# Filter-network sine layers: argument reduction in turns, with the latent and context columns handed over separately between the vector, scalar and tensor engines

A Trainium2 kernel in raw Bass, reviewed for correctness before it was run.

## The reference

~~~python
import math, functools
import jax, jax.numpy as jnp
from jax import lax
import numpy as np
D_MODEL = 1024
BATCH = 1
SEQ = 128
DEPTH = 1
DEC_BATCH = 1
DEC_SEQ = 512
PAST_LEN = 128
GRID_W = 64
H_ATT = 8
HEAD_DIM = 64
D_ATT = H_ATT * HEAD_DIM
D_HYENA = 512
D_MIX = D_ATT + D_HYENA
D_IN = 3 * D_ATT + 3 * D_HYENA
NA_ROWS = 8
NA_COLS = 16
Q_BLOCK = 128
SHORT_CONV = 3
FILTER_BANDS = 16
EMB_DIM = 1 + 2 * FILTER_BANDS
FILTER_FF = 64
DECAY_TARGET = 1e-2
FAST_DECAY_PCT = 0.3
SLOW_DECAY_PCT = 1.5
MIN_DECAY = math.log(DECAY_TARGET) / SLOW_DECAY_PCT
MAX_DECAY = math.log(DECAY_TARGET) / FAST_DECAY_PCT
N_GROUPS = 4
EXPERTS_PER_GROUP = 4
N_EXPERTS = N_GROUPS * EXPERTS_PER_GROUP
TOP_K = 2
D_EXPERT = 512
N_MOD = 6
EPS = 1e-6
NEG_INF = -1e30
kernel_name = "hybrid_na_hyena_hmoe_diffusion_step"
f32 = jnp.float32
def rms_norm(x, g):
    xf = x.astype(f32)
    y = xf * lax.rsqrt(jnp.mean(xf * xf, axis=-1, keepdims=True) + EPS)
    return (y * g.astype(f32)).astype(x.dtype)
def ada_mod(cond, w, b):
    m = jax.nn.silu(cond) @ w + b
    m = m.reshape(cond.shape[0], N_MOD, 1, D_MODEL)
    return tuple(m[:, i] for i in range(N_MOD))
def split_projection(proj):
    B, L, _ = proj.shape
    q, k, v, hy = jnp.split(proj, [D_ATT, 2 * D_ATT, 3 * D_ATT], axis=-1)
    shp = (B, L, H_ATT, HEAD_DIM)
    return q.reshape(shp), k.reshape(shp), v.reshape(shp), hy
def context_attention(q, k, v):
    B, S, H, Dh = q.shape
    nb = S // Q_BLOCK
    qb = (q * (Dh ** -0.5)).reshape(B, nb, Q_BLOCK, H, Dh).transpose(1, 0, 2, 3, 4)
    def block(qi):
        s = jnp.einsum('bqhd,bkhd->bhqk', qi, k).astype(f32)
        p = jax.nn.softmax(s, axis=-1).astype(v.dtype)
        return jnp.einsum('bhqk,bkhd->bqhd', p, v)
    o = lax.map(block, qb)
    return o.transpose(1, 0, 2, 3, 4).reshape(B, S, H * Dh)
def neighbourhood_attention(q, k, v, k_ctx, v_ctx, rpb):
    B, L, H, Dh = q.shape
    rows = L // GRID_W
    kh = min(NA_ROWS, rows)
    r = np.arange(rows)
    rs = np.clip(r - kh // 2, 0, rows - kh)
    row_idx = rs[:, None] + np.arange(kh)[None, :]
    col = np.arange(GRID_W)
    cs = np.clip(col - NA_COLS // 2, 0, GRID_W - NA_COLS)
    col_mask = (col[None, :] >= cs[:, None]) & (col[None, :] < cs[:, None] + NA_COLS)
    dr = row_idx - r[:, None] + NA_ROWS - 1
    dc = np.clip(col[None, :] - col[:, None] + NA_COLS - 1, 0, 2 * NA_COLS - 2)
    qg = (q * (Dh ** -0.5)).reshape(B, rows, GRID_W, H, Dh)
    kg = k.reshape(B, rows, GRID_W, H, Dh)[:, row_idx]
    vg = v.reshape(B, rows, GRID_W, H, Dh)[:, row_idx]
    s_lat = jnp.einsum('brqhd,brkwhd->bhrqkw', qg, kg).astype(f32)
    bias = rpb[:, dr[:, None, :, None], dc[None, :, None, :]].astype(f32)
    s_lat = jnp.where(col_mask[:, None, :], s_lat + bias[None], NEG_INF)
    s_ctx = jnp.einsum('brqhd,bchd->bhrqc', qg, k_ctx).astype(f32)
    nk = kh * GRID_W
    s = jnp.concatenate([s_lat.reshape(B, H, rows, GRID_W, nk), s_ctx], axis=-1)
    p = jax.nn.softmax(s, axis=-1).astype(v.dtype)
    p_lat = p[..., :nk].reshape(B, H, rows, GRID_W, kh, GRID_W)
    p_ctx = p[..., nk:]
    o = (jnp.einsum('bhrqkw,brkwhd->brqhd', p_lat, vg)
         + jnp.einsum('bhrqc,bchd->brqhd', p_ctx, v_ctx))
    return o.reshape(B, L, H * Dh)
def short_conv(u, w, b):
    L = u.shape[1]
    pad = SHORT_CONV // 2
    up = jnp.pad(u, ((0, 0), (pad, pad), (0, 0)))
    y = b
    for j in range(SHORT_CONV):
        y = y + up[:, j:j + L] * w[j]
    return y
def hyena_filters(L, w1, b1, w2, b2, w3, freq):
    t = jnp.linspace(0.0, 1.0, L, dtype=f32)[:, None]
    w = 2.0 * math.pi * jnp.arange(L, dtype=f32)[:, None] / L
    fb = jnp.linspace(1e-4, FILTER_BANDS - 1, FILTER_BANDS, dtype=f32)[None, :]
    z = jnp.concatenate([t, jnp.cos(fb * w), -jnp.sin(fb * w)], axis=-1)
    fr = freq.astype(f32)
    h = jnp.sin(fr * (z @ w1.astype(f32) + b1.astype(f32)))
    h = jnp.sin(fr * (h @ w2.astype(f32) + b2.astype(f32)))
    h = h @ w3.astype(f32)
    deltas = jnp.abs(jnp.linspace(MIN_DECAY, MAX_DECAY, D_HYENA, dtype=f32))
    decay = jnp.exp(-t * deltas[None, :])
    return h[:, :D_HYENA] * decay, h[:, D_HYENA:] * decay
def bidirectional_long_conv(u, h_fwd, h_bwd):
    L = u.shape[1]
    n = 2 * L
    two_sided = jnp.concatenate([h_fwd, jnp.zeros((1, D_HYENA), f32), h_bwd[1:][::-1]], axis=0)
    U = jnp.fft.rfft(u, n=n, axis=1)
    K = jnp.fft.rfft(two_sided, n=n, axis=0)
    return jnp.fft.irfft(U * K[None], n=n, axis=1)[:, :L]
def hyena_mixer(hy, lp):
    L = hy.shape[1]
    uc = short_conv(hy, lp['conv_w'], lp['conv_b'])
    x0, x1, v = jnp.split(uc, 3, axis=-1)
    z = (v * x1).astype(f32)
    h_fwd, h_bwd = hyena_filters(L, lp['filt_w1'], lp['filt_b1'], lp['filt_w2'],
                                 lp['filt_b2'], lp['filt_w3'], lp['filt_freq'])
    y = bidirectional_long_conv(z, h_fwd, h_bwd) + z * lp['hyena_skip'].astype(f32)
    return (y * x0.astype(f32)).astype(hy.dtype)
def hier_moe(h, lp):
    B, L, D = h.shape
    xt = h.reshape(B * L, D)
    g_prob = jax.nn.softmax((xt @ lp['router_grp_w']).astype(f32) + lp['router_grp_b'].astype(f32), axis=-1)
    g_idx = jnp.argmax(g_prob, axis=-1)
    g_w = jnp.take_along_axis(g_prob, g_idx[:, None], axis=-1)
    e_logit = ((xt @ lp['router_exp_w']).astype(f32) + lp['router_exp_b'].astype(f32))
    e_logit = e_logit.reshape(-1, N_GROUPS, EXPERTS_PER_GROUP)
    e_logit = jnp.take_along_axis(e_logit, g_idx[:, None, None], axis=1)[:, 0]
    e_prob = jax.nn.softmax(e_logit, axis=-1)
    top_w, top_i = lax.top_k(e_prob, TOP_K)
    top_w = top_w / jnp.sum(top_w, axis=-1, keepdims=True)
    expert_id = g_idx[:, None] * EXPERTS_PER_GROUP + top_i
    combine = jnp.sum(jax.nn.one_hot(expert_id, N_EXPERTS, dtype=f32) * (g_w * top_w)[..., None], axis=1)
    hid = jax.nn.silu(jnp.einsum('td,edf->tef', xt, lp['w_gate'])) * jnp.einsum('td,edf->tef', xt, lp['w_up'])
    hid = hid * combine[..., None].astype(hid.dtype)
    out = jnp.einsum('tef,efd->td', hid, lp['w_down'])
    return out.reshape(B, L, D)
def trunk_layer(x, cond, lp, attend):
    sh1, sc1, gt1, sh2, sc2, gt2 = ada_mod(cond, lp['w_ada'], lp['b_ada'])
    h = rms_norm(x, lp['norm1_g']) * (1.0 + sc1) + sh1
    q, k, v, hy = split_projection(h @ lp['w_in'])
    att = attend(q, k, v)
    hyo = hyena_mixer(hy, lp)
    merged = jnp.concatenate([rms_norm(att, lp['gnorm_att']), rms_norm(hyo, lp['gnorm_hyena'])], axis=-1)
    x = x + gt1 * (merged @ lp['w_out'])
    h2 = rms_norm(x, lp['norm2_g']) * (1.0 + sc2) + sh2
    x = x + gt2 * hier_moe(h2, lp)
    return x, k, v
def setup_inputs(seed: int = 0) -> dict:
    key = jax.random.key(seed)
    ks = jax.random.split(key, 40)
    nrm = lambda k, shape, s: jax.random.normal(k, shape, f32) * s
    return {
        'x_prompt': nrm(ks[0], (BATCH, SEQ, D_MODEL), 1.0),
        'x_sample': nrm(ks[1], (DEC_BATCH, DEC_SEQ, D_MODEL), 1.0),
        'cache_k': nrm(ks[2], (DEC_BATCH, DEPTH, PAST_LEN, H_ATT, HEAD_DIM), 1.0),
        'cache_v': nrm(ks[3], (DEC_BATCH, DEPTH, PAST_LEN, H_ATT, HEAD_DIM), 1.0),
        'c': nrm(ks[4], (DEC_BATCH, D_MODEL), 1.0),
        'c_ctx': nrm(ks[5], (D_MODEL,), 1.0),
        'w_ada': nrm(ks[6], (DEPTH, D_MODEL, N_MOD * D_MODEL), 0.5 * D_MODEL ** -0.5),
        'b_ada': nrm(ks[7], (DEPTH, N_MOD * D_MODEL), 0.05),
        'norm1_g': 1.0 + nrm(ks[8], (DEPTH, D_MODEL), 0.02),
        'w_in': nrm(ks[9], (DEPTH, D_MODEL, D_IN), D_MODEL ** -0.5),
        'rpb': nrm(ks[10], (DEPTH, H_ATT, 2 * NA_ROWS - 1, 2 * NA_COLS - 1), 0.5),
        'conv_w': nrm(ks[11], (DEPTH, SHORT_CONV, 3 * D_HYENA), SHORT_CONV ** -0.5),
        'conv_b': nrm(ks[12], (DEPTH, 3 * D_HYENA), 0.02),
        'filt_w1': nrm(ks[13], (DEPTH, EMB_DIM, FILTER_FF), EMB_DIM ** -0.5),
        'filt_b1': nrm(ks[14], (DEPTH, FILTER_FF), 0.02),
        'filt_w2': nrm(ks[15], (DEPTH, FILTER_FF, FILTER_FF), FILTER_FF ** -0.5),
        'filt_b2': nrm(ks[16], (DEPTH, FILTER_FF), 0.02),
        'filt_w3': nrm(ks[17], (DEPTH, FILTER_FF, 2 * D_HYENA), FILTER_FF ** -0.5),
        'filt_freq': 1.0 + nrm(ks[18], (DEPTH, FILTER_FF), 0.1),
        'hyena_skip': nrm(ks[19], (DEPTH, D_HYENA), 1.0),
        'gnorm_att': 1.0 + nrm(ks[20], (DEPTH, D_ATT), 0.02),
        'gnorm_hyena': 1.0 + nrm(ks[21], (DEPTH, D_HYENA), 0.02),
        'w_out': nrm(ks[22], (DEPTH, D_MIX, D_MODEL), D_MIX ** -0.5),
        'norm2_g': 1.0 + nrm(ks[23], (DEPTH, D_MODEL), 0.02),
        'router_grp_w': nrm(ks[24], (DEPTH, D_MODEL, N_GROUPS), D_MODEL ** -0.5),
        'router_grp_b': nrm(ks[25], (DEPTH, N_GROUPS), 0.01),
        'router_exp_w': nrm(ks[26], (DEPTH, D_MODEL, N_EXPERTS), D_MODEL ** -0.5),
        'router_exp_b': nrm(ks[27], (DEPTH, N_EXPERTS), 0.01),
        'w_gate': nrm(ks[28], (DEPTH, N_EXPERTS, D_MODEL, D_EXPERT), D_MODEL ** -0.5),
        'w_up': nrm(ks[29], (DEPTH, N_EXPERTS, D_MODEL, D_EXPERT), D_MODEL ** -0.5),
        'w_down': nrm(ks[30], (DEPTH, N_EXPERTS, D_EXPERT, D_MODEL), D_EXPERT ** -0.5),
        'final_g': 1.0 + nrm(ks[31], (D_MODEL,), 0.02),
    }
def reference(x_prompt, x_sample, cache_k, cache_v, c, c_ctx,
              w_ada, b_ada, norm1_g, w_in, rpb, conv_w, conv_b,
              filt_w1, filt_b1, filt_w2, filt_b2, filt_w3, filt_freq, hyena_skip,
              gnorm_att, gnorm_hyena, w_out, norm2_g,
              router_grp_w, router_grp_b, router_exp_w, router_exp_b,
              w_gate, w_up, w_down, final_g):
    xp = x_prompt
    xs = x_sample
    k_states = []
    v_states = []
    for l in range(DEPTH):
        lp = {
            'w_ada': w_ada[l], 'b_ada': b_ada[l], 'norm1_g': norm1_g[l], 'w_in': w_in[l],
            'conv_w': conv_w[l], 'conv_b': conv_b[l],
            'filt_w1': filt_w1[l], 'filt_b1': filt_b1[l], 'filt_w2': filt_w2[l],
            'filt_b2': filt_b2[l], 'filt_w3': filt_w3[l], 'filt_freq': filt_freq[l],
            'hyena_skip': hyena_skip[l], 'gnorm_att': gnorm_att[l], 'gnorm_hyena': gnorm_hyena[l],
            'w_out': w_out[l], 'norm2_g': norm2_g[l],
            'router_grp_w': router_grp_w[l], 'router_grp_b': router_grp_b[l],
            'router_exp_w': router_exp_w[l], 'router_exp_b': router_exp_b[l],
            'w_gate': w_gate[l], 'w_up': w_up[l], 'w_down': w_down[l],
        }
        xp, k_ctx_new, v_ctx_new = trunk_layer(xp, c_ctx[None, :], lp, context_attention)
        k_states.append(k_ctx_new)
        v_states.append(v_ctx_new)
        attend_lat = functools.partial(neighbourhood_attention, k_ctx=cache_k[:, l],
                                       v_ctx=cache_v[:, l], rpb=rpb[l])
        xs, _, _ = trunk_layer(xs, c, lp, attend_lat)
    y_prompt = rms_norm(xp, final_g)
    y_sample = rms_norm(xs, final_g)
    new_k = jnp.stack(k_states, axis=1)
    new_v = jnp.stack(v_states, axis=1)
    return (y_prompt, y_sample, new_k, new_v)
_drawn_inputs = setup_inputs
def setup_inputs(seed=0):
    import zlib
    import numpy as np
    out = dict(_drawn_inputs(seed))
    spreads = {}
    factors = {'norm1_g': 3.099,
     'conv_b': 5.926,
     'filt_b1': 5.33,
     'filt_b2': 3.489,
     'gnorm_att': 8.0,
     'gnorm_hyena': 8.0,
     'norm2_g': 4.809,
     'router_grp_b': 8.0,
     'router_exp_b': 8.0,
     'final_g': 22.686,
     'cache_k': 8.0,
     'cache_v': 8.0,
     'rpb': 8.0}
    for name, (base, spread) in spreads.items():
        noise = np.random.default_rng([zlib.crc32(name.encode()), seed]).standard_normal(out[name].shape)
        drawn = base * np.exp(spread * noise) if base else spread * noise
        out[name] = __import__('jax').numpy.asarray(drawn.astype(out[name].dtype))
    for name, factor in factors.items():
        out[name] = (out[name] * factor).astype(out[name].dtype)
    return out
~~~

## The kernel before

This version passed the check below.

Parts that the change does not touch are left out, as marked.

~~~python
import math
from contextlib import ExitStack
import numpy as np
import concourse.bass as bass
from concourse import mybir
F32 = mybir.dt.float32
F16 = mybir.dt.float16
F32R = mybir.dt.float32r
I32 = mybir.dt.int32
U32 = mybir.dt.uint32
ALU = mybir.AluOpType
ACT = mybir.ActivationFunctionType
AX = mybir.AxisListType.X
P = 128
D = 1024
KT = D // P
LAT, CTX = 512, 128
TOK = LAT + CTX
NT = TOK // P
CT = NT - 1
H, DH = 8, 64
CH = 512
CB = CH // P
GRID_W, NA_ROWS, NA_COLS = 64, 8, 16
ROWS = LAT // GRID_W
FF, EMB = 64, 33
NG, EPG = 4, 4
NE = NG * EPG
FE = 512
EPS = 1e-6
TWO_PI = 2.0 * math.pi
ROUND = 1.5 * 2.0 ** 23
PI_A = float(np.float32(6.28125))
PI_B = float(np.float32(np.float32(1.9353071795e-3) * 1.0))
PI_B = float(np.floor(PI_B * 2 ** 22) / 2 ** 22)
PI_C = float(np.float32(TWO_PI - PI_A - PI_B))
CAP = 128
W_SCALE = 1024.0
BASE = 2048
QW = 1024
HALVES = 2
KEPT = 2
SUM_BANKS = [(2, 3), (4, 7), (5, 6), (2, 3), (4, 7)]
WQ, WK, WV, WX0, WX1, WVH = range(6)
HY = [WVH, WX1, WX0]
ADA_GROUPS, ADA_PARTS = 3, 4
AW = 2048
QUAD = 32
def key_tiles(b):
    return [t for t in (b - 1, b, b + 1) if 0 <= t < CT] if b < CT else []
PAIRS = H // 2
def heads(v):
    return 2 * v, 2 * v + 1
STEPS = PAIRS * NT + 9
FILL = {2: [("wh", 0, 0)], 3: [("wh", 1, 0)], 4: [("wh", 2, 0)], 5: [("wh", 3, 0)], 6: [("wh", 0, 1)],
        7: [("wa", 0, 0)], 8: [("wa", 0, 1)], 9: [("wh", 1, 1)], 10: [("wh", 2, 1)], 11: [("wa", 1, 0)],
        12: [("wa", 1, 1), ("h2", 0)], 13: [("wh", 3, 1)], 14: [("wh", 4, 0)], 15: [("wa", 2, 0)],
        16: [("wa", 2, 1), ("h2", 1)], 17: [("wh", 4, 1)], 19: [("wa", 3, 0)], 20: [("wa", 3, 1)],
        21: [("wa", 4, 0)], 22: [("wa", 4, 1)]}
ROUTE_BEHIND_VALUES = {PAIRS * NT: 2}
ROUTER_STEP = 9
LOGITS_AT = {13: 0, 17: 1, 21: 2}
ROUTE_LAST_STEP = PAIRS * NT + 2
SUMS = [f for v in range(STEPS) for f in FILL.get(v, ()) if f[0] != "h2"]
LATE_STEP = PAIRS * NT + 1
ADDED = {f: i + 1 for i, f in enumerate(SUMS)}
# ... lines 67 to 72 left out
def psum_jobs():
# ... lines 74 to 80 left out
    def add_route(b):
# ... lines 82 to 84 left out
        add(("rp", b), "dve", 7)
    for layer in range(2):
        for i in range(2):
            add((f"mlp{layer + 1}", i), "dve")
        if layer == 0:
            add(("ckT",), "act")
    for t in range(NT):
# ... lines 92 to 174 left out
JOBS = psum_jobs()
JOB = {name: i for i, (name, _, _) in enumerate(JOBS)}
ORD = {}
LATER = {("ast", NT - 1): ("wa", NT - 1, 0)}
# ... lines 179 to 183 left out
LOADS = [(("ada", 0, 0), 0), (("ada", 0, 1), 1), (("ada", 0, 2), 2), (("ada", 0, 3), 3), (("win", WVH), 0),
# ... lines 185 to 187 left out
CHUNKS = [c for c, _ in LOADS]
IN_SLOT = [s for _, s in LOADS]
NRING = 4
NCH = len(CHUNKS)
CHUNK = {c: i for i, c in enumerate(CHUNKS)}
ARRIVED = [16 * IN_SLOT[:i + 1].count(IN_SLOT[i]) for i in range(NCH)]
ESLOTS = 6
ESLOT = [1, 2, 0, 3, 4, 5]
PROJ = [(w, CHUNK[("win", w)]) for w in HY + [WQ, WK, WV]]
WIN_KB = [[167, 171, 140, 125], [182, 186, 190, 194], [167, 171, 140, 178],
          [188, 192, 167, 171], [178, 182, 188, 192], [0, 4, 8, 12]]
HYROW = range(3)
HALF = LAT // 2
FRONT = 3 * P
# ... lines 202 to 215 left out
LAST_JOB = last_jobs()
def program(nc, a, outs):
    ctx = ExitStack()
    with ctx:
        def sb(name, shape, dt=F32):
            return ctx.enter_context(nc.sbuf_tensor(name, shape, dt))
        def sem(name):
            return ctx.enter_context(nc.semaphore(name))
        bank = [ctx.enter_context(nc.psum_tensor(f"bank{i}", [P, 512], F32)) for i in range(8)]
        KB = 256
        def part(name, kb, shape, dt=F32R):
            if not kb:
                with nc.sbuf_tensor(name, shape, dt) as t:
                    return t
            with nc.sbuf_tensor(name + "_before", [P, int(kb * KB)], F32), nc.sbuf_tensor(name, shape, dt) as t:
# ... lines 231 to 239 left out
        WP = [[part(f"WP{c}{r}", kb, [P, QW]) for r, kb in enumerate(kbs)] for c, kbs in enumerate(WIN_KB)]
        WH = part("WH", 128, [P, HALVES, 4, QW])
        slot_kb = [0, 16, 32, 48, 164, 180]
        slot = [part(f"slot{i}", kb, [P, 4 * QW], F32)[:, :] for i, kb in enumerate(slot_kb)]
        WL = [part(f"WL{i}", kb, [P, 4, QW]) for i, kb in enumerate(slot_kb)]
# ... lines 245 to 267 left out
        UW = 644
# ... lines 269 to 273 left out
        SD = at(0, 2, 2, 2, CH)
# ... lines 275 to 281 left out
        V = at(114.25, NT, CH)
# ... lines 283 to 286 left out
        PT = at(8, 2, 4, P)
# ... lines 288 to 321 left out
        mraw = at(145, KT, 2)
        mlp_c = net[:, TOK + 3 * FF:TOK + 3 * FF + 3]
        w12 = net[0:FF, TOK:TOK + 3 * FF].rearrange("p (a n) -> p a n", n=FF)
        maskb = sb("maskb", [P, 3, 3 * NA_COLS])
        dftp = sb("dftp", [P, 4, P])
# ... lines 327 to 329 left out
        A = sb("assigned_to", [P, NT, NE], F16)
# ... lines 331 to 352 left out
        SETS = NG + 1
# ... lines 354 to 371 left out
        m_dram = nc.dram_tensor("m_scratch", [2, 6 * D], F32).ap()
        h2_dram = nc.dram_tensor("h2_scratch", [TOK, D], F32).ap()
        rs_dram = nc.dram_tensor("r_scratch", [2, NG + NE], F32).ap()
        y_dram = nc.dram_tensor("y_scratch", [2 * TOK, D], F32).ap()
# ... lines 376 to 388 left out
        w3n_ok = sem("w3_negated")
        gt1_in, g2_in, sh2_in, tail_in = sem("gt1_in"), sem("g2_in"), sem("sh2_in"), sem("tail_in")
        act_chain, dve_chain, pool_chain = sem("act_chain"), sem("dve_chain"), sem("pool_chain")
        consts_ok = sem("consts_ok")
        cond_ok = sem("cond_ok")
        sin_arg, sin_ok = sem("sin_arg"), sem("sin_ok")
        filt_ok = sem("filt_ok")
        x_rt, x_rs, xn_ok = sem("x_rt"), sem("x_rs"), sem("xn_ok")
        conv_ok, z_ok = sem("conv_ok"), sem("z_ok")
        tap_ok = sem("conv_tap_ok")
        y_ok = sem("y_ok")
        hyo_ok, hsq_ok, hg_ok = sem("hyo_ok"), sem("hsq_ok"), sem("hyena_gained")
        hrt = sem("h_root")
        kv_out = sem("kv_out")
        tm_ok = sem("bias_ok")
        mx_ok, p_ok = sem("mx_ok"), sem("p_ok")
        att_rt = sem("att_root")
        pv_ok = sem("pv_ok")
        wt2_ok = sem("x1_ok")
        n_rt, h2_ok = sem("n_rt"), sem("h2_ok")
        h2_out, last_h2_out = [sem("h2_out0"), sem("h2_out1")], sem("last_h2_out")
        route_e, route_a, route_ok = sem("route_exp_arg"), sem("route_exp_ok"), sem("route_ok")
        ew_in = [sem(f"expert_w_in{i}") for i in range(ESLOTS)]
        epsb = sb("epsb", [P, 1])
        att_ok = sem("att_ok")
        hy_rt, x1_ok = sem("hyena_root"), sem("last_x1_ok")
        assigned, shifted = sem("assigned"), sem("ranks_shifted")
        g2_done = sem("gain2_done")
        gather_go = sem("gather_go")
        sel_ok, idx_full, idx_ok = sem("sel_ok"), sem("idx_full"), sem("idx_ok")
        xg_in = [sem("xg_in0"), sem("xg_in1")]
        high_ok = [sem(f"weight_high_ok_{w}") for w in ("gate", "up", "down")]
        low_ok = [sem(f"weight_low_ok_{w}") for w in ("gate", "up", "down")]
        used = [sem(f"weight_used_{w}") for w in ("gate", "up", "down")]
        xgT_full, xh_ok, xl_ok = sem("xgT_full"), sem("xgT_high_ok"), sem("xgT_low_ok")
        sil_ok, hid_ok = sem("silu_ok"), sem("hid_ok")
        hidT_full, hh_ok, hl_ok = sem("hidT_full"), sem("hidT_high_ok"), sem("hidT_low_ok")
        y_out = [sem("y_out0"), sem("y_out1")]
        yab_in = [[sem(f"results_in{t}{k}") for k in range(2)] for t in range(NT)]
        f_mul, f_sum, both_ok = sem("sum_gated"), sem("sum_full"), sem("results_added")
        sidx_ok, dest_ok = sem("scatter_idx_ok"), sem("dest_ok")
        parts_ok, first_w_full, slot_w_ok = sem("weight_parts_ok"), sem("first_slot_weights_full"), sem("slot_weight_ok")
        table_zero, selT_ok = sem("table_zero"), sem("last_selection_ok")
        zeros_ok = sem("zeros_ok")
        yH_ok, yL_ok = sem("last_high_ok"), sem("last_low_ok")
        x_final = sem("x_final")
        g2row_in, pn_ok = sem("g2row_in"), sem("probs_normed")
        x1_sq = sem("x1_squared")
        osq_ok, osum_ok, hsum_ok = sem("osq_ok"), sem("osum_ok"), sem("hsum_ok")
# ... lines 438 to 458 left out
        def win_low(dve, c, r):
            i = PROJ[c][1]
            dve.wait_ge(wp_high, 4 * c + r + 1)
            dve.tensor_tensor(WL[IN_SLOT[i]][:, r, :], slot[IN_SLOT[i]][:, r * QW:(r + 1) * QW],
                              WP[c][r][:, :].bitcast(F32), ALU.subtract).then_inc(wp_low, 1)
        def expert_steps(eng, p, step):
            for m in range(3):
# ... lines 466 to 636 left out
        def _(pool):
# ... lines 638 to 668 left out
            def bias(u):
# ... lines 670 to 673 left out
                kind = 0 if b == 0 else 2 if b == CT - 1 else 1
                for j, t in enumerate(kts):
                    dt = t - b + 1
                    out = Tm[:, u % 3, P * (1 + j):P * (2 + j)].rearrange("p (r c) -> p r c", c=NA_COLS)
                    in1 = base[:, h, :, dt * NA_COLS:(dt + 1) * NA_COLS]
                    in0 = maskb[:, kind, dt * NA_COLS:(dt + 1) * NA_COLS].unsqueeze(1)\
                        .broadcast_to([P, NA_ROWS, NA_COLS])
                    last = pool.tensor_tensor(out, in0, in1, ALU.subtract)
                last.then_inc(tm_ok, 1)
            def add_up(f):
                _, b, n = f
# ... lines 685 to 698 left out
            for v in range(-1, STEPS):
# ... lines 700 to 708 left out
                for u in heads(v + 2) if v >= 0 else (3,):
                    if u < CT * H:
                        bias(u)
                if v % PAIRS == 3 and 0 <= v // PAIRS - 2 < NT - 1:
# ... lines 713 to 756 left out
                    pool.wait_ge(y_out[s], pairs * 16)
                with pool.Fori(1, NT + 1) as p:
                    one_pass(p)
                pool.sem_inc(stores_ok, 1)
        @block.scalar
        def _(act):
            n_chain = [0]
            def link(ins):
                n_chain[0] += 1
                ins.then_inc(act_chain, 1)
                act.wait_ge(act_chain, n_chain[0])
            act.dma_start(cond[:, :, :], a["cond"]).then_inc(in_cond, 16)
            act.dma_start(craw, a["ck"]).then_inc(in_ctx, 16)
            act.dma_start(g1c[:, :], a["g1c"]).then_inc(in_cols, 16)
            act.dma_start(cwb[:, :, :, :], a["cwb"]).then_inc(in_cols, 16)
            act.dma_start(chn[:, :, :], a["chn"]).then_inc(in_cols, 16)
            def load_bias(g):
                act.dma_start(b_buf[g], a["b_ada"][g]).then_inc(b_in[g], 16)
            load_bias(0)
            act.wait_ge(in_cond, 16)
            act.wait_ge(scond_ok, 1)
            act.activation(scond[:, :, 0:2], cond[:, :, :], ACT.Silu).then_inc(cond_ok, 1)
            for layer in range(2):
                n = (FF, P)[layer]
                act.wait_ge(sin_arg, layer + 1)
                act.activation(mh[layer][0:n, :], mtmp[0][0:n, :], ACT.Sin).then_inc(sin_ok, 1)
                if layer == 0:
                    b = full(act, "ckT")
                    drain(act.copy(ckT[:, :, :].rearrange("p a b -> p (a b)"), b[:, :]), "ckT")
            for t in range(NT):
                act.wait_ge(x_in[t], 16)
                link(act.activation(xn[:, t, :], x[:, t, :], ACT.Square, scale=1.0 / 32.0,
                                    accum_out=ss[:, 0, t:t + 1]))
            act.wait_ge(consts_ok, 2)
            act.activation(ss[:, 1, :], ss[:, 0, :], ACT.Sqrt, bias=epsb[:, :]).then_inc(x_rt, 1)
            act.wait_ge(x_rs, 1)
            for t in range(NT):
                act.activation(xn[:, t, :], x[:, t, :], ACT.Copy, scale=ss[:, 2, t:t + 1]).then_inc(xn_ok, 1)
            for kt in range(2):
                for ri in range(2):
                    b = full(act, "kf", kt, ri, 1)
                    drain(act.copy(kodd[:, kt, ri, :], b[:, :]), "kf", kt, ri, 1)
            for r in range(2):
                win_high(act, 0, r)
            act.wait_ge(in_cols, 48)
            act.wait_ge(xn_ok, NT)
            act.wait_ge(mcol_ok, 1)
            for k in range(1, KT, 2):
                b = full(act, "xT", k)
                drain(act.activation(hT[:, k, 0:LAT], b[:, :], ACT.Identity, scale=mcol[:, 0, k, 0:1],
                                     bias=mcol[:, 1, k, 0:1]), "xT", k)
            b = full(act, "xTp", 1)
            for j in range(4):
                k = 4 + j
                ins = act.activation(hT[:, k, LAT:TOK], b[:, j * P:(j + 1) * P], ACT.Identity, scale=mcol[:, 0, k, 1:2],
                                     bias=mcol[:, 1, k, 1:2])
            drain(ins, "xTp", 1)
# ... lines 814 to 824 left out
            def conv_input(c, cb):
# ... lines 826 to 830 left out
                dst = ustrip[:, cb, 1:1 + LAT].rearrange("p (r b c) -> p b r c", r=ROWS, c=NA_COLS)
                drain(act.copy(dst[:, 0:CT - 1], b[:, 0:FRONT].rearrange("p (b r c) -> p b r c", r=ROWS, c=NA_COLS)), "hy", c, cb)
                if c == 1:
                    full(act, "hyp", 0, 1)
                if c < 2 or cb < 2:
                    win_high(act, c + 1, cb)
            def conv_rest(c, pair):
                two = slice(2 * pair, 2 * pair + 2)
                b = full(act, "hyp", c, pair)[:, :].rearrange("p (a n) -> p a n", a=2)
                dst = ustrip[:, two, 1:1 + LAT].rearrange("p a (r b c) -> p b a r c", r=ROWS, c=NA_COLS)
                act.copy(dst[:, CT - 1], b[:, :, 0:P].rearrange("p a (r c) -> p a r c", c=NA_COLS))
                drain(act.copy(ustrip[:, two, LAT + 2:LAT + 2 + CTX], b[:, :, P:P + CTX]), "hyp", c, pair)
                have(act, "hyp", c, pair)
                for d in range(2 * pair, 2 * pair + 2):
                    dst = (z[:, d], ctmp[:, d % 2], x0[:, d])[c][:, 0:UW - 3]
                    if c == 1 and d >= 2:
                        act.wait_ge(z_ok, d - 1)
                    act.activation(dst, ustrip[:, d, 1:UW - 2], ACT.Identity, scale=cwb[:, HYROW[c], d, 1:2],
                                   bias=cwb[:, HYROW[c], d, 3:4]).then_inc(tap_ok, 1)
            for cb in range(CB):
# ... lines 851 to 874 left out
            def hyena_gain():
# ... lines 876 to 879 left out
                for cb in range(CB):
                    act.activation(hyoT[:, cb, :], hyoT[:, cb, :], ACT.Copy, scale=chn[:, 1, cb:cb + 1]).then_inc(hg_ok, 1)
            for ch, dst, scale in (("q", QT, -DH ** -0.5), ("k", KTt, 1.0)):
                for cb in range(CB):
                    b = full(act, ch, cb)
                    drain(act.activation(dst[:, cb, 0:FRONT], b[:, 0:FRONT], ACT.Copy, scale=scale), ch, cb)
                    if ch == "k":
                        win_high(act, 5, cb)
# ... lines 888 to 908 left out
            have(act, "nk")
            act.dma_start(outs["v"], V[:, CT, :]).then_inc(kv_out, 16)
            act.dma_start(outs["k"], nkb).then_inc(kv_out, 16)
            act.wait_ge(g2_done, 1)
# ... lines 913 to 934 left out
            def last_x1_square(half, dst, done):
                act.wait_ge(x1_ok, half + 1)
                act.activation(sq_out[:, half * 512:(half + 1) * 512], x[:, NT - 1, half * 512:(half + 1) * 512], ACT.Square,
                               scale=1.0 / 32.0, accum_out=dst).then_inc(done, 1)
            act.wait_ge(hrt, 1)
            act.activation(ss[:, 6, :], ss[:, 5, :], ACT.Sqrt, scale=1.0 / CH, bias=epsb[:, :]).then_inc(hy_rt, 1)
            for v in range(-1, STEPS):
                if v + 1 < PAIRS * NT:
# ... lines 943 to 996 left out
            def results(n, s):
                act.wait_ge(used[2], n * 4 + 4)
                wait_past(act, y_out[s], (n - s) * 8)
                act.activation(yout[:, s, 0:512], bank[5][:, :], ACT.Copy, scale=1.0 / W_SCALE)
                act.activation(yout[:, s, 512:1024], bank[6][:, :], ACT.Copy, scale=1.0 / W_SCALE).then_inc(y_cp, 1)
            def step(p, i, s, m=None):
                n = (i + p * pairs) * 2 + s
# ... lines 1004 to 1036 left out
            def kept_high(n, s):
                act.wait_ge(used[2], n * 4 + 4)
                for h in range(2):
                    act.activation(yH[s][:, h * 512:(h + 1) * 512], kept_bank(s, h), ACT.Copy, scale=1.0 / W_SCALE).then_inc(yH_ok, 1)
            full(act, "rt", NT - 1)
            def one_pass(p, then=None):
# ... lines 1043 to 1049 left out
            def roots(again):
                for t in range(NT):
                    act.wait_ge(x_final, again * NT + t + 1)
                    link(act.activation(sqd, yab[:, t, 1, :], ACT.Square, scale=1.0 / 32.0, accum_out=ss[:, 0, t:t + 1]))
                    act.activation(ss[:, 1, t:t + 1], ss[:, 0, t:t + 1], ACT.Sqrt, bias=epsb[:, :]).then_inc(f_rt, 1)
            one_pass(0, rest_of_routing)
# ... lines 1056 to 1063 left out
                    one_pass(p)
                roots(1)
        @block.vector
        def _(dve):
            n_chain = [0]
            def link(ins):
                n_chain[0] += 1
                ins.then_inc(dve_chain, 1)
                dve.wait_ge(dve_chain, n_chain[0])
            dve.memset(epsb[:, :], EPS).then_inc(consts_ok, 1)
            dve.wait_ge(in_mlp, 16)
            def ada(g):
                dve.wait_ge(b_in[g], 16)
                b = full(dve, "ada", g)
                m = mrow[g]
                if g == 2:
                    dve.wait_ge(m_out[0], 64)
                drain(dve.tensor_tensor(m, b[:, :], b_buf[g], ALU.add), "ada", g)
                if g == 2:
                    dve.wait_ge(g2row_in, 16)
                    have(dve, "ada", g)
                    rows = slice(0, 2 * QUAD)
                    dve.scalar_tensor_tensor(out=m[rows], in0=m[rows], scalar=1.0, in1=g2row[rows], op0=ALU.add, op1=ALU.mult)\
                       .then_inc(g2_done, 1)
            for layer in range(2):
                n = (FF, P)[layer]
                v, k = mtmp[0][0:n, :], mtmp[1][0:n, :]
                if layer:
                    dve.wait_ge(sin_ok, 1)
                for i, (lo, hi) in enumerate(((0, LAT), (LAT, TOK))):
                    b = full(dve, f"mlp{layer + 1}", i)
                    drain(dve.tensor_scalar(v[:, lo:hi], b[0:n, 0:hi - lo], mlp_c[0:n, layer:layer + 1], mlp_c[0:n, 2:3],
                                            ALU.add, ALU.mult), f"mlp{layer + 1}", i)
                have(dve, f"mlp{layer + 1}", 1)
                link(dve.tensor_scalar(k, v, 1.0 / TWO_PI, ROUND, ALU.mult, ALU.add))
                link(dve.tensor_scalar(k, k, ROUND, None, ALU.subtract))
                for part in (PI_A, PI_B, PI_C):
                    link(dve.scalar_tensor_tensor(out=v, in0=k, scalar=-part, in1=v, op0=ALU.mult, op1=ALU.add))
                last = dve.tensor_scalar(v, v, 3.1415925, -3.1415925, ALU.min, ALU.max)
                if layer:
                    link(last)
                    link(dve.memset(v[FF:P, 0:1], 0.0))
                    last = dve.memset(v[FF:P, LAT:LAT + 1], 0.0)
                last.then_inc(sin_arg, 1)
                if layer == 0:
                    dve.wait_ge(in_w3, 16)
                    dve.tensor_scalar(mw3[FF:P, 1, :], mw3[FF:P, 0, :], -1.0, None, ALU.mult).then_inc(w3n_ok, 1)
            dve.wait_ge(in_dec, 16)
            for t in range(NT):
                for d, dst in enumerate((s_flt, d_flt)):
                    b = full(dve, "filt", t, d)
                    drain(dve.tensor_tensor(dst[:, t, :], b[:, :], dec[:, t, :], ALU.mult), "filt", t, d)
            dve.wait_ge(x_rt, 1)
            dve.reciprocal(ss[:, 2, :], ss[:, 1, :]).then_inc(x_rs, 1)
            def fold(job, kt, odd, dst):
                for ri in range(2):
                    b = full(dve, job, kt, ri, 0)
                    have(dve, job, kt, ri, 1)
                    dve.tensor_tensor(dst[:, 0, ri, :], b[:, :], odd[:, kt, ri, :], ALU.add)
                    drain(dve.tensor_tensor(dst[:, 1, ri, :], b[:, :], odd[:, kt, ri, :], ALU.subtract), job, kt, ri, 0)
            fold("kf", 0, kodd, K[:, 0])
            ada(0)
            dve.wait_ge(in_cols, 48)
            b = full(dve, "mcol")
            mc = b[:, :].rearrange("p (q v h r) -> p v h q r", q=4, v=2, r=QUAD)
            for v, dst in ((0, mcol[:, 1]), (1, mraw)):
                ins = dve.tensor_copy(dst.rearrange("p (h q) c -> p h q c", q=4), mc[:, v, :, :, 0:2])
            drain(ins, "mcol")
# ... lines 1132 to 1137 left out
            def input_low(k):
                dve.wait_ge(hTh_ok, k + 1)
                part = (slice(None), k, slice(0, LAT)) if k < KT else (slice(None), slice(None), slice(LAT, TOK))
                dve.tensor_tensor(hTl[part], hT[part], hTh[part].bitcast(F32), ALU.subtract).then_inc(hTl_ok, 1)
            for k in range(0, KT, 2):
                b = full(dve, "xT", k)
# ... lines 1144 to 1158 left out
            full(dve, "kfp", 1)
            for lo, hi in ((0, 1), (LAT + 1, LAT + 2), (UW - 2, UW)):
                dve.memset(ustrip[:, :, lo:hi], 0.0).then_inc(strip_ok, 1)
            n = 0
            for c in range(3):
# ... lines 1164 to 1187 left out
            link(dve.tensor_tensor(Kp[:, 1, :], Kp[:, 1, :], Kp[:, 0, :], ALU.add))
            dve.tensor_tensor(Kp[:, 0, :], p0, p1, ALU.subtract).then_inc(y_ok, 1)
            for kt in range(2):
                fold("uf", kt, uodd, SD[:, kt])
            have(dve, "uf", 1, 1, 0)
            for kt in range(2):
# ... lines 1194 to 1197 left out
                link(dve.tensor_tensor(kr, si, kr, ALU.mult))
                dve.tensor_tensor(sr, ytmp[:, 0], ytmp[:, 1], ALU.subtract)
                link(dve.tensor_tensor(si, ki, kr, ALU.add))
                dve.tensor_tensor(K[:, kt, 0], SD[:, kt, 0], SD[:, kt, 1], ALU.add)
                dve.tensor_tensor(K[:, kt, 1], SD[:, kt, 0], SD[:, kt, 1], ALU.subtract).then_inc(y_ok, 1)
                dve.wait_ge(y_ok, kt + 2)
            ada(1)
# ... lines 1205 to 1239 left out
            def scores(u):
# ... lines 1241 to 1246 left out
                else:
                    dve.wait_ge(tm_ok, CT * H)
                drain(dve.tensor_tensor_reduce(sc[:, u % 4, 0:n], b[:, 0:n], Tm[:, u % 3, 0:n], 1.0, 3.0e38,
                                               ALU.add, ALU.min, nmx[:, u % 4:u % 4 + 1]), "s", u)
# ... lines 1251 to 1283 left out
            def shifted_half(b, g):
                cols = slice(g * 512, (g + 1) * 512)
                dve.scalar_tensor_tensor(out=h2[:, b % 2, cols], in0=h2[:, b % 2, cols], scalar=ss[:, 2, b:b + 1],
                                         in1=SH2[b // CT][:, cols], op0=ALU.mult, op1=ALU.add).then_inc(h2_ok, 1)
            def modulated(b):
                dve.wait_ge(wt2_ok, ADDED[("wa", b, 1)])
# ... lines 1290 to 1421 left out
            def numbers(n, s, weights=True):
                dve.wait_ge(idx_full, n + 1)
                wait_past(dve, xg_in[s], (n - s) * 8)
                dve.tensor_scalar(idx[:, s, :], bank[7][:, 0:2], float(BASE), None, ALU.add).then_inc(idx_ok, 1)
                if weights:
                    slot_weight(n, s, 2)
# ... lines 1428 to 1441 left out
            def low_parts(w, n, s, quarters=range(4)):
                for r in quarters:
                    dve.wait_ge(high_ok[w], n * 4 + (r + 1))
                    dve.tensor_tensor(quarter_low(n, s, w, r), quarter(n, s, w, r),
                                      WH[:, high_half(w, s), r, :].bitcast(F32), ALU.subtract).then_inc(low_ok[w], 1)
            def step(p, i, s, m=None):
                n = (i + p * pairs) * 2 + s
# ... lines 1449 to 1492 left out
            def hidden_low(n):
                dve.wait_ge(hh_ok, n)
                high, low = (v[:, :, :].rearrange("p a b -> p (a b)") for v in turned_hidden(n))
                dve.tensor_tensor(low, bank[4][:, :], high.bitcast(F32), ALU.subtract).then_inc(hl_ok, 1)
            def selection(s):
                dve.wait_ge(idx_ok, NE)
# ... lines 1499 to 1501 left out
            def kept_low(s):
                for h in range(2):
                    half = slice(h * 512, (h + 1) * 512)
                    dve.wait_ge(yH_ok, 2 * s + h + 1)
                    dve.scalar_tensor_tensor(out=yL[s][:, half], in0=kept_bank(s, h), scalar=1.0 / W_SCALE,
                                             in1=yH[s][:, half].bitcast(F32), op0=ALU.mult, op1=ALU.subtract).then_inc(yL_ok, 1)
            def both_results(t):
                for k in range(2):
                    dve.wait_ge(yab_in[t][k], 16)
                dve.tensor_tensor(yab[:, t, 0], yab[:, t, 0], yab[:, t, 1], ALU.add).then_inc(both_ok, 1)
            def rest_of_routing():
# ... lines 1513 to 1534 left out
                dve.wait_ge(consts_ok, 2)
                dve.tensor_scalar(over[0:1, 0:1], most[0:1, :], float(CAP), None, ALU.is_gt).then_inc(route_ok, 1)
                link(dve.tensor_copy(choices(1), w_first))
                link(dve.tensor_tensor(w_rest, w_first, choices(1), ALU.subtract))
                link(dve.tensor_copy(choices(2), w_rest))
                link(dve.tensor_tensor(choices(3), w_rest, choices(2), ALU.subtract))
                for s in range(2):
                    dve.tensor_copy(pair[:, s, 2:5, :].unsqueeze(3), choice[:, 1:4, :, s:s + 1]).then_inc(parts_ok, 1)
# ... lines 1543 to 1560 left out
            def gated(t, again):
                for h in range(2):
                    half = slice(h * 512, (h + 1) * 512)
                    dve.wait_ge(f_sum, 2 * (again * NT + t) + h + 1)
                    dve.tensor_tensor(yab[:, t, 1, half], bank[SUM_BANKS[t][h]][:, :], gt2[:, t // CT, half],
                                      ALU.mult).then_inc(f_mul, 1)
            def added(t, again):
# ... lines 1568 to 1587 left out
            with dve.If(v > 0):
                dve.tensor_scalar(rankm[:, :, :], rankm[:, :, :], float(CAP), None, ALU.add).then_inc(shifted, 1)
                dve.wait_ge(shifted, 1)
                with dve.Fori(1, NT + 1) as p:
                    dve.tensor_scalar(rankm[:, :, :], rankm[:, :, :], -float(CAP), None, ALU.add).then_inc(shifted, 1)
                    dve.wait_ge(shifted, p + 1)
                    one_pass(p)
# ... lines 1595 to 1607 left out
        def _(pe):
# ... lines 1609 to 1616 left out
            def group(out, terms, start=True):
                for i, (l, r) in enumerate(terms):
                    ins = pe.matmul(out, l, r, start=(i == 0), stop=(i == len(terms) - 1))
                return ins
            def chunk(c):
                i = CHUNK[c]
                pe.wait_ge(chunk_in[IN_SLOT[i]], ARRIVED[i])
                return slot[IN_SLOT[i]]
            def turn(out, src):
                return pe.transpose(out, src, ident[:, :])
            pe.wait_ge(consts_ok, 2)
            def ada(g, part):
                W = chunk(("ada", g, part)).rearrange("p (k n) -> p k n", n=AW)
                b = open_bank("ada", g) if part == 0 else bank[7]
                for k in range(2):
                    for q in range(4):
                        rows = slice(q * QUAD, (q + 1) * QUAD)
                        ins = pe.matmul(b[rows, :], scond[:, 2 * part + k, :], W[:, k, q * 512:(q + 1) * 512],
                                        start=part + k == 0, stop=part == ADA_PARTS - 1 and k == 1)
                if part == ADA_PARTS - 1:
                    close(ins)
                else:
                    ins.then_inc(ada_used, 1)
            pe.wait_ge(in_mlp, 16)
            for layer in range(2):
                src, k, w, n = (zf, EMB, w12[0:EMB, 0, :], FF) if layer == 0 else (mh[0], FF, w12[:, 1:3, :], P)
                w = w if layer == 0 else w.rearrange("p a b -> p (a b)")
                if layer:
                    pe.wait_ge(sin_ok, 1)
                for i, (lo, hi) in enumerate(((0, LAT), (LAT, TOK))):
                    b = open_bank(f"mlp{layer + 1}", i)
                    close(pe.matmul(b[0:n, 0:hi - lo], w, src[0:k, lo:hi], start=True, stop=True))
                if layer == 0:
                    pe.wait_ge(in_ctx, 16)
                    b = open_bank("ckT")
                    for cb in range(CB):
                        ins = turn(b[:, cb * P:(cb + 1) * P], craw[:, cb * P:(cb + 1) * P])
                    close(ins)
            pe.wait_ge(cond_ok, 1)
            ada(0, 0)
            pe.wait_ge(sin_ok, 2)
            pe.wait_ge(w3n_ok, 1)
            for t in range(NT):
                for d in range(2):
                    b = open_bank("filt", t, d)
                    close(pe.matmul(b[:, :], mh[1][:, t * P:(t + 1) * P], mw3[:, d, :], start=True, stop=True))
                if t == 1:
                    ada(0, 1)
            def context(jobp, tile_p):
                for ri in range(2):
                    b = open_bank(jobp, ri)
                    close(pe.matmul(b[:, :], dftp[:, ri, :], tile_p[ri], start=True, stop=True))
            def spectrum(job, kt, F, tiles, parities=(1, 0)):
                for par in parities:
                    for ri in range(2):
                        b = open_bank(job, kt, ri, par)
                        close(group(b[:, :], [(F[:, par, ri, t, kt * P:(kt + 1) * P], tiles[ri][:, 2 * par + t, :])
                                              for t in range(2)]))
            have(pe, "filt", NT - 1, 1)
            pe.wait_ge(in_fwd, 16)
            spectrum("kf", 0, fwd, (s_flt, d_flt))
            ada(0, 2)
            ada(0, 3)
            spectrum("kf", 1, fwd, (s_flt, d_flt), (1,))
            have(pe, "ada", 0)
            b = open_bank("mcol")
            for q in range(4):
                ins = turn(b[:, q * P:(q + 1) * P], mrow[0][:, q * P:(q + 1) * P])
# ... lines 1685 to 1687 left out
            for k in range(KT):
                b = open_bank("xT", k)
                for t in range(CT):
                    ins = turn(b[:, t * P:(t + 1) * P], xn[:, t, k * P:(k + 1) * P])
                close(ins)
            for g in range(2):
                b = open_bank("xTp", g)
                for j in range(4):
                    k = 4 * g + j
                    ins = turn(b[:, j * P:(j + 1) * P], xn[:, CT, k * P:(k + 1) * P])
                close(ins)
            pe.wait_ge(in_dft, 16)
            context("kfp", (s_flt[:, CT, :], d_flt[:, CT, :]))
            def products(out, l, r, first, last):
                for i, (u, v) in enumerate(((0, 0), (0, 1), (1, 0))):
                    ins = pe.matmul(out, l[u], r[v], start=first and i == 0, stop=last and i == 2)
                return ins
            def split_group(out, terms, c=None):
                for k, (l, r) in enumerate(terms):
                    if c is not None and k % 2 == 0:
                        pe.wait_ge(wp_low, 4 * c + k // 2 + 1)
                    ins = products(out, l, r, k == 0, k == len(terms) - 1)
                return ins
            def win_parts(c, k, lo, hi):
                cols = slice(k % 2 * 512 + lo, k % 2 * 512 + hi)
                return WP[c][k // 2][:, cols], WL[IN_SLOT[PROJ[c][1]]][:, k // 2, cols]
            def input_parts(k, lo, hi):
                return hTh[:, k, lo:hi], hTl[:, k, lo:hi]
            def project(job, jobp, c):
                rest = TOK - FRONT
# ... lines 1718 to 1754 left out
            for t in range(NT):
                b = open_bank("zT", t)
                lo = 2 * P * (t % 2) + t // 2
                cols = slice(lo, lo + 2 * P - 1, 2) if t < CT else slice(LAT + 1, LAT + 1 + CTX)
                for cb in range(CB):
                    ins = turn(b[:, cb * P:(cb + 1) * P], z[:, cb, cols])
                close(ins)
            have(pe, "zT", NT - 1)
            F = chunk(("tables",)).rearrange("p (d a b t k) -> p d a b t k", d=2, a=2, b=2, k=HALF)
            context("ufp", (zt[:, CT, :], zt[:, CT, :]))
            for kt in range(2):
                spectrum("uf", kt, F[:, 0], (zt, zt))
# ... lines 1767 to 1878 left out
            def mixed(f):
                kind, b, n = f
                W = chunk(("wout", n)).rearrange("p (k n) -> p k n", n=512)
# ... lines 1882 to 2028 left out
def constants():
# ... lines 2030 to 2064 left out
    return {
        "zf": np.concatenate(feats, 1).astype(f), "dec": np.concatenate(decs, 0).astype(f),
        "dft": dft.astype(f), "dftp": dftp.astype(f), "maskb": maskb.astype(f),
        "iota": np.tile(np.arange(P + 1, dtype=np.float16), (P, 1)),
        "toks": np.tile(np.arange(TOK, dtype=np.float16), (P, 1)),
        "tid": (np.arange(NT)[None, :] * P + np.arange(P)[:, None] - BASE).astype(np.float16),
    }
def kernel(**inp):
# ... lines 2073 to 2090 left out
    net[0:FF, TOK + FF:TOK + 3 * FF] = np.tile(g["filt_w2"][0], (1, 2))
    net[:, TOK + 3 * FF:TOK + 3 * FF + 3] = np.tile(np.stack([g["filt_b1"][0], g["filt_b2"][0], g["filt_freq"][0]], 1), (2, 1))
    arrays = {
# ... lines 2094 to 2101 left out
        "net": net, "w3": np.tile(np.concatenate([g["filt_w3"][0][:, :CH], g["filt_w3"][0][:, CH:]], 0), (1, 2)),
# ... lines 2103 to 2109 left out
    for name, v in arrays.items():
        v = np.ascontiguousarray(v)
        sent["in_" + name] = v
        a[name] = nc.dram_tensor("in_" + name, v.shape, mybir.dt.from_np(v.dtype), kind="ExternalInput").ap()
    shapes = {"y": (TOK, D), "k": (CTX, CH), "v": (CTX, CH)}
    outs = {n: nc.dram_tensor("out_" + n, s, F32, kind="ExternalOutput").ap() for n, s in shapes.items()}
# ... lines 2116 to 2122 left out
~~~

## The change

The Hyena filter network needs sin(freq · (x + b)) in two layers. The change scales the frequency by 1/2π once, so the pre-activation comes out in turns. It then takes off the nearest whole number with two vector operations and lets the Sin activation multiply by 2π through its `scale`, which replaces the three-part reduction and the clamp. Each layer is also handed over in two column ranges, latent and context, so the scalar and tensor engines can start on the first while the second is still being reduced.

~~~diff
--- before.py
+++ after.py
@@ -29,12 +29,9 @@
 FE = 512
 EPS = 1e-6
 TWO_PI = 2.0 * math.pi
 ROUND = 1.5 * 2.0 ** 23
-PI_A = float(np.float32(6.28125))
-PI_B = float(np.float32(np.float32(1.9353071795e-3) * 1.0))
-PI_B = float(np.floor(PI_B * 2 ** 22) / 2 ** 22)
-PI_C = float(np.float32(TWO_PI - PI_A - PI_B))
+TURN = -float(np.nextafter(np.float32(TWO_PI), np.float32(0)))
 CAP = 128
 W_SCALE = 1024.0
 BASE = 2048
 QW = 1024
@@ -409,8 +406,9 @@
         h2_out, last_h2_out = [sem("h2_out0"), sem("h2_out1")], sem("last_h2_out")
         route_e, route_a, route_ok = sem("route_exp_arg"), sem("route_exp_ok"), sem("route_ok")
         ew_in = [sem(f"expert_w_in{i}") for i in range(ESLOTS)]
         epsb = sb("epsb", [P, 1])
+        turns = sb("frequency_in_turns", [P, 1])
         att_ok = sem("att_ok")
         hy_rt, x1_ok = sem("hyena_root"), sem("last_x1_ok")
         assigned, shifted = sem("assigned"), sem("ranks_shifted")
         g2_done = sem("gain2_done")
@@ -777,10 +775,11 @@
             act.wait_ge(scond_ok, 1)
             act.activation(scond[:, :, 0:2], cond[:, :, :], ACT.Silu).then_inc(cond_ok, 1)
             for layer in range(2):
                 n = (FF, P)[layer]
-                act.wait_ge(sin_arg, layer + 1)
-                act.activation(mh[layer][0:n, :], mtmp[0][0:n, :], ACT.Sin).then_inc(sin_ok, 1)
+                for i, (lo, hi) in enumerate(((0, LAT), (LAT, TOK))):
+                    act.wait_ge(sin_arg, 2 * layer + i + 1)
+                    act.activation(mh[layer][0:n, lo:hi], mtmp[0][0:n, lo:hi], ACT.Sin, scale=TURN).then_inc(sin_ok, 1)
                 if layer == 0:
                     b = full(act, "ckT")
                     drain(act.copy(ckT[:, :, :].rearrange("p a b -> p (a b)"), b[:, :]), "ckT")
             for t in range(NT):
@@ -1084,28 +1083,25 @@
                     have(dve, "ada", g)
                     rows = slice(0, 2 * QUAD)
                     dve.scalar_tensor_tensor(out=m[rows], in0=m[rows], scalar=1.0, in1=g2row[rows], op0=ALU.add, op1=ALU.mult)\
                        .then_inc(g2_done, 1)
+            link(dve.tensor_scalar(turns[:, :], mlp_c[:, 2:3], 1.0 / TWO_PI, None, ALU.mult))
             for layer in range(2):
                 n = (FF, P)[layer]
-                v, k = mtmp[0][0:n, :], mtmp[1][0:n, :]
-                if layer:
-                    dve.wait_ge(sin_ok, 1)
                 for i, (lo, hi) in enumerate(((0, LAT), (LAT, TOK))):
+                    v, k = mtmp[0][0:n, lo:hi], mtmp[1][0:n, lo:hi]
+                    if layer:
+                        dve.wait_ge(sin_ok, i + 1)
                     b = full(dve, f"mlp{layer + 1}", i)
-                    drain(dve.tensor_scalar(v[:, lo:hi], b[0:n, 0:hi - lo], mlp_c[0:n, layer:layer + 1], mlp_c[0:n, 2:3],
+                    drain(dve.tensor_scalar(v, b[0:n, 0:hi - lo], mlp_c[0:n, layer:layer + 1], turns[0:n, :],
                                             ALU.add, ALU.mult), f"mlp{layer + 1}", i)
-                have(dve, f"mlp{layer + 1}", 1)
-                link(dve.tensor_scalar(k, v, 1.0 / TWO_PI, ROUND, ALU.mult, ALU.add))
-                link(dve.tensor_scalar(k, k, ROUND, None, ALU.subtract))
-                for part in (PI_A, PI_B, PI_C):
-                    link(dve.scalar_tensor_tensor(out=v, in0=k, scalar=-part, in1=v, op0=ALU.mult, op1=ALU.add))
-                last = dve.tensor_scalar(v, v, 3.1415925, -3.1415925, ALU.min, ALU.max)
-                if layer:
-                    link(last)
-                    link(dve.memset(v[FF:P, 0:1], 0.0))
-                    last = dve.memset(v[FF:P, LAT:LAT + 1], 0.0)
-                last.then_inc(sin_arg, 1)
+                    have(dve, f"mlp{layer + 1}", i)
+                    link(dve.tensor_scalar(k, v, ROUND, None, ALU.add))
+                    last = dve.scalar_tensor_tensor(out=v, in0=k, scalar=ROUND, in1=v, op0=ALU.subtract, op1=ALU.subtract)
+                    if layer:
+                        link(last)
+                        last = dve.memset(mtmp[0][FF:P, lo:lo + 1], 0.0)
+                    last.then_inc(sin_arg, 1)
                 if layer == 0:
                     dve.wait_ge(in_w3, 16)
                     dve.tensor_scalar(mw3[FF:P, 1, :], mw3[FF:P, 0, :], -1.0, None, ALU.mult).then_inc(w3n_ok, 1)
             dve.wait_ge(in_dec, 16)
@@ -1640,11 +1636,11 @@
             pe.wait_ge(in_mlp, 16)
             for layer in range(2):
                 src, k, w, n = (zf, EMB, w12[0:EMB, 0, :], FF) if layer == 0 else (mh[0], FF, w12[:, 1:3, :], P)
                 w = w if layer == 0 else w.rearrange("p a b -> p (a b)")
-                if layer:
-                    pe.wait_ge(sin_ok, 1)
                 for i, (lo, hi) in enumerate(((0, LAT), (LAT, TOK))):
+                    if layer:
+                        pe.wait_ge(sin_ok, i + 1)
                     b = open_bank(f"mlp{layer + 1}", i)
                     close(pe.matmul(b[0:n, 0:hi - lo], w, src[0:k, lo:hi], start=True, stop=True))
                 if layer == 0:
                     pe.wait_ge(in_ctx, 16)
@@ -1653,11 +1649,12 @@
                         ins = turn(b[:, cb * P:(cb + 1) * P], craw[:, cb * P:(cb + 1) * P])
                     close(ins)
             pe.wait_ge(cond_ok, 1)
             ada(0, 0)
-            pe.wait_ge(sin_ok, 2)
             pe.wait_ge(w3n_ok, 1)
             for t in range(NT):
+                if t in (0, CT):
+                    pe.wait_ge(sin_ok, 3 + t // CT)
                 for d in range(2):
                     b = open_bank("filt", t, d)
                     close(pe.matmul(b[:, :], mh[1][:, t * P:(t + 1) * P], mw3[:, d, :], start=True, stop=True))
                 if t == 1:
~~~

## The check

The check is the build for the chip, then a run in the instruction-level simulator with its race detector on. The run must end, and the outputs must be finite and agree with the reference within bounds. The ways it can end:

A. it passes
B. a data race: two accesses to the same memory (SBUF, PSUM or DRAM) that nothing orders, a PSUM bank conflict among them
C. a semaphore race: a wait that different increments can meet, or an increment or clear that is not ordered with a wait and can change what the wait sees
D. deadlock or hang: instructions wait on each other for ever, whether the build finds the cycle, the simulator stops, or the run times out
E. NaN or inf turns up in an output or on the way
F. wrong values: finite, but they differ from the reference by more than the check allows
G. a read of memory that was never written or still holds another tile's data, or an access out of bounds
H. the build refuses the kernel: no space, an operand or instruction that the hardware rules do not allow, or a check of the builder such as low-precision accumulation
I. the chip stops the program with an error

## The review, before the run

**Arithmetic.** The first operation gives v = (psum + b)·freq/2π. `tensor_scalar(k, v, ROUND, None, ALU.add)` stores v + 1.5·2^23 as fp32, so k − ROUND is the nearest integer. The `scalar_tensor_tensor` computes (k − ROUND) − v, which is minus the fraction. TURN is negative, so the sign comes back right.

**Sine range.** The fraction is at most 0.5 and the subtraction is exact. TURN is the float below fl(2π), about 6.283185005, so the argument reaches at most 3.1415925. That equals the old clamp and stays inside π.

**Error.** Arguments reach perhaps 15 rad, about 2.4 turns. The roundings of 1/2π, of `turns` and of v cost at most about 3e-6 rad. TURN's own deficit adds 1.5e-7 rad. The reference's fp32 argument carries about 1e-6, so only a near tie in the router could notice.

**`turns`.** It is written after `dve.wait_ge(in_mlp, 16)` and closed by `link`. It reads column 2 of `mlp_c` on 128 partitions; the host tiles that column to all of them, and layer 1 already read it at n = P. Both pointer scalars should be fp32. The tensor adds one [P, 1] allocation, a small space risk.

**`sin_arg`.** The vector engine increments once per (layer, i): 1, 2, 3, 4. The scalar engine waits for `2 * layer + i + 1`: the same four values. In layer 0 the increment sits on the `scalar_tensor_tensor`. In layer 1 that instruction goes to `link` and the memset carries the increment, so no instruction is given both.

**`sin_ok`.** The scalar engine increments four times, in order, and is the only incrementer.
- The tensor engine waits 1 and 2 before the `mlp2` matmuls, which read `mh[0]` columns 0:512 and 512:640. Each count covers its range.
- It then waits `3 + t // CT`, so 3 at t = 0 and 4 at t = 4. Tiles 0 to 3 read `mh[1]` columns 0:512 and tile 4 reads 512:640.
- The vector engine waits `i + 1` before it overwrites `mtmp[0]` in layer 1, so the layer 0 Sin has finished reading that range.

**Scratch `k`.** Layer 1 writes `mtmp[1]` over bytes the layer 0 `scalar_tensor_tensor` read. That read precedes `sin_arg`, which precedes `sin_ok`, so it is ordered. Within one layer the two ranges are disjoint. `have(dve, ..., i)` and `link` order each same-engine read after write.

**Zeroed columns.** `mtmp[0][FF:P, lo:lo + 1]` hits columns 0 and LAT, as before, after `link(last)`. Sin of a zero stays zero.

**PSUM.** Open, full and drain order is unchanged: mlp1 0, mlp1 1, ckT, mlp2 0, mlp2 1, filt. Vector and scalar engines touch only banks whose `full` they waited for.

**Deadlock.** Layer 0 needs only inputs and the constants behind `consts_ok` and `scond_ok`. `mlp2` 0 needs `sin_ok` 1, which needs `sin_arg` 1. The ckT drain follows both layer 0 sines and depends on nothing later. `w3n_ok` comes before the vector engine's layer 1 waits. There is no cycle.

**Least trusted place.** The `filt` matmuls of tiles 0 to 3 used to start after all sines had ended; now they start at `sin_ok` 3. The vector engine can therefore write `s_flt` and `d_flt` while the scalar engine still reads `mtmp[0]` columns 512:640. This is safe only if those tiles do not share bytes with `mtmp[0]`, and the placement is in omitted lines. An omitted wait still using the old `sin_ok` count of 2 would be the same kind of fault. Jobs after tile 4 are behind `sin_ok` 4. Aliases among `mtmp`, `mh` and `zf` at equal column offsets would stay ordered range by range.

Chances: A 80%, B 8%, C 2%, D 2%, E 1%, F 3%, G 1%, H 3%, I 0%.

Forecast: A

## The result

The version passed the check. It also gave the right result on a Trainium2 chip.

## Which parts matter

Each of these was run through the same check:

- the change without its part at lines 781 to 782 (from `act.wait_ge(sin_arg, layer + 1)`) of the kernel before: read memory that it had not written, or went out of bounds ("RuntimeError: Attempt to read data for sbuf tensor big (id: 111) accessed memory that's partially uninitialized")
- the change without its part at lines 1644 to 1647 (from `if layer:`) of the kernel before: failed with a data race ("RaceCondition: Single-core race (core 0) / WRITE(big) without proper synchronization with prior op READ(big) which is PE instruction #8, but this WRITE is only synchronized with PE instructions through #2. / Prior Instruction I-5028 :  PE Matmult out=[dt.float32@bank4_set:[[512, 128], [1, 128]]] in=[dt.float32@big_set+36736:[[50688, 64], [1, 128]], dt.float32@big_set+35008:[[50688, 64], [1, 128]]] start_tensor_calc=True stop_tensor_calc=True tile_size=(64, 128) tile_position=(0, 0)  update:S[pe_bank_full]++1")

## Why

**The hand-over from the vector to the scalar engine.** The vector engine now raises `sin_arg` once per layer and column range, so it reaches 1, 2, 3 and 4. The scalar engine waits with `act.wait_ge(sin_arg, 2 * layer + i + 1)` and reads only `mtmp[0][0:n, lo:hi]`. Each count therefore covers exactly the columns that the following Sin reads.

A run decides this place. With the old lines 781 to 782 kept, the scalar engine waits for `layer + 1` and reads all 640 columns. In layer 0 the count 1 is reached when only columns 0 to 511 have been written. The simulator stopped with "accessed memory that's partially uninitialized" in tensor `big`. That fits columns 512 to 639 of `mtmp[0]`, though the message does not name the columns.

**The hand-over from the scalar to the tensor engine.** The Sin of each range raises `sin_ok`, again 1 to 4. Each `mlp2` matmul waits with `pe.wait_ge(sin_ok, i + 1)` before it reads `mh[0]` in its own range.

With the old single wait for 1 kept, the run failed with a data race. The reported read is "PE instruction #8". Counting the array instructions from one, there are two `mlp1` matmuls, four `ckT` transposes (`CB` is 4), `mlp2` 0 and `mlp2` 1. The eighth is `mlp2` 1. Its printed shape, 64 rows in, 128 partitions out and 128 columns, agrees.

The write is synchronised "only ... through #2". The second Sin of layer 0 fits: it follows `sin_arg` 2, which follows the full bank of `mlp1` 1, the second matmul. It writes `mh[0]` columns 512 to 639, which `mlp2` 1 reads. The message does not name the writer, so this is an inference.

**Reuse of `mtmp[0]` in layer 1.** The vector engine overwrites a range only after `dve.wait_ge(sin_ok, i + 1)`, so the layer 0 Sin has read it. The wait on the `mlp2` bank through `full` gives the same order, because `mlp2` `i` itself waits for `sin_ok` `i + 1`. With the tensor engine's waits in place, a wait for 1 in both ranges here would, on this reading, still leave the second range ordered (not run).

**The filter matmuls.** `pe.wait_ge(sin_ok, 3 + t // CT)` gives 3 at `t` = 0 and 4 at `t` = 4. Tiles 0 to 3 read `mh[1]` columns 0 to 511, and tile 4 reads the rest. The vector engine may now write `s_flt` and `d_flt` while the last Sin still reads `mtmp[0]`. The placement is in omitted lines. The full version passed with the race detector on, so no unordered overlap was found there.

**The numbers.** `tensor_scalar(k, v, ROUND, None, ALU.add)` stores the sum in fp32, so the later subtraction of `ROUND` gives a whole number. The next operation yields that number minus v, and the negative `TURN` restores the sign. Half of `TURN` is, in size, about 3.1415925, the bound of the old clamp. A positive `TURN`, or fl(2π) without `nextafter`, is a variation that no run above tries.

**Order on one engine.** The Trainium skill, "VectorE: DVE Perf Modes", states that the drain after an operation does not make a same-engine read after a write safe. In these layers the code uses `have` after the `drain(...)` call and `link` after the operations whose result the next vector operation reads or overwrites.

**Not settled.** No run isolates the vector engine's wait, the filter wait, `turns` or `TURN`. The size of the error against the bound is not shown.

## On a chip

This version also gave the right result on a Trainium2 chip, so the simulator pass does not stand alone here. That is one reported result: whether the smaller hand-overs save time is shown by nothing above, and the accuracy of the chip's Sin under the new `scale` was not measured separately.

## The review in hindsight

The forecast was right. The step that decided it was matching each semaphore count with the column range it must cover: `sin_arg` "1, 2, 3, 4" against `2 * layer + i + 1`, and for `sin_ok` "Each count covers its range." The two runs with a part left out broke exactly these two pairings, one with an unwritten read and one with a race.

The place named as least trusted, the filter matmuls released at `sin_ok` 3, rested on addresses in omitted lines. Naming it as open and still forecasting a pass was sound; the full version passed with the race detector on.

The figure "perhaps 15 rad" was an estimate and no run measures it. The bound on the Sin argument does not hang on it, because the rounding holds far beyond that range. The error estimate of about 3e-6 rad does, since it grows with the argument. No real flaw shows in the review.

## What to carry to other kernels

When one hand-over is split into several smaller ones, list every wait on the semaphore again and check that its count covers the bytes the next instruction reads. Leaving one consumer with its old wait gave an unwritten read on the scalar engine, whose old full-width read was kept too, and a data race on the tensor engine. Check each consumer separately, and the writers that reuse the buffer as well.
